# A change to a kernel

A Trainium2 kernel in raw Bass. Each change is traced through the code before it is run; then its result is given, and at the end why.

## The inputs

From the reference program:

~~~python
D_MODEL = 1024
BATCH = 1
SEQ = 256
DEPTH = 2
D_MIX = D_MODEL
D_FF = 2816
NSA_HEADS = 8
NSA_KV_GROUPS = 2
NSA_HEAD_DIM = 64
NSA_GROUP_SIZE = NSA_HEADS // NSA_KV_GROUPS
NSA_OUT = NSA_HEADS * NSA_HEAD_DIM
NSA_KV_DIM = NSA_KV_GROUPS * NSA_HEAD_DIM
CMP_BLOCK = 32
CMP_STRIDE = 16
SLC_BLOCK = 64
SLC_TOPK = 8
WINDOW = 512
Q_BLOCK = 128
POOL_WINDOWS = (2, 4, 8, 16)
POOL_GROUPS = 4
POOL_GROUP_DIM = 64
POOL_DIM = POOL_GROUPS * POOL_GROUP_DIM
GLA_HEADS = 4
GLA_KEY_DIM = 32
GLA_VAL_DIM = 64
GLA_GATE_RANK = 16
GLA_TAU = 16.0
GLA_CHUNK = 64
GLA_QK = GLA_HEADS * GLA_KEY_DIM
GLA_OUT = GLA_HEADS * GLA_VAL_DIM
IN_SPLITS = (NSA_OUT, NSA_KV_DIM, NSA_KV_DIM, NSA_KV_DIM, NSA_KV_DIM, NSA_KV_DIM, NSA_KV_DIM,
             3 * NSA_HEADS, POOL_DIM, GLA_QK, GLA_QK, GLA_OUT, GLA_GATE_RANK, GLA_OUT)
D_IN = NSA_OUT + 6 * NSA_KV_DIM + 3 * NSA_HEADS + POOL_DIM + 2 * GLA_QK + 2 * GLA_OUT + GLA_GATE_RANK
ALPHA = (2.0 * DEPTH) ** 0.25
LN_EPS = 1e-5
def setup_inputs(seed=0):
    out = dict(first_inputs(seed))
    for name, value in second_inputs(seed + 1).items():
        if name != "x":
            out[name + "_2"] = value
    return out
def setup_inputs(seed=0):
    import zlib
    import numpy as np
    out = dict(_drawn_inputs(seed))
    spreads = {}
    factors = {'cmp_pe': 3.684,
     'gla_ba': 3.363,
     'gla_norm_g': 3.501,
     'ada_b_2': 2.834,
     'ln_mix_b_2': 3.331,
     'ln_ffn_g_2': 8.388,
     'ln_ffn_b_2': 9.415,
     'mlstm_conv_b_2': 4.379,
     'mlstm_norm_w_2': 35.122,
     'mlstm_skip_2': 42.294,
     's5_lambda_re_2': 64.0,
     's5_lambda_im_2': 54.36,
     's5_b_re_2': 47.824,
     's5_b_im_2': 63.448,
     's5_c_re_2': 63.232,
     's5_c_im_2': 49.792,
     's5_log_dt_2': 40.752,
     's5_b_glu_2': 23.86,
     'ln_mix_g_2': 3.007}
    for name, (base, spread) in spreads.items():
        noise = np.random.default_rng([zlib.crc32(name.encode()), seed]).standard_normal(out[name].shape)
        drawn = base * np.exp(spread * noise) if base else spread * noise
        out[name] = __import__('jax').numpy.asarray(drawn.astype(out[name].dtype))
    for name, factor in factors.items():
        out[name] = (out[name] * factor).astype(out[name].dtype)
    return out
~~~

## The kernel

This version passes the check below. Parts that the changes do not touch are left out, as marked.

~~~python
from contextlib import ExitStack
import numpy as np
import concourse.bass as bass
from concourse import mybir
F32 = mybir.dt.float32
F32R = mybir.dt.float32r
U32 = mybir.dt.uint32
ALU = mybir.AluOpType
ACT = mybir.ActivationFunctionType
AX_X = mybir.AxisListType.X
P = 128
SEQ = 256
NT = SEQ // P
D = 1024
KD = D // P
DEPTH = 2
D_FF = 2816
CHUNK = 512
# ... lines 19 to 47 left out
SLOT = KD * CHUNK
# ... lines 49 to 102 left out
    def inc(self, name, rep=0):
        assert self.at[name] + rep * len(self.names) == self.made + 1, (name, self.names[self.made % len(self.names)])
        self.made += 1
        return self.sem, 1
    def after(self, name, rep=0):
        return self.sem, rep * len(self.names) + self.at[name]
class Panel:
    def __init__(self, slot, landed, over, before):
        self.slot, self.landed, self.over, self.before = slot, landed, over, before
# ... lines 112 to 115 left out
    def take(self, slot=None, dmas=1, over=None):
        if slot is None:
            slot = self.next
            self.next = (slot + 1) % SLOTS
        self.landed[slot][0] += 16 * dmas
        if over is None:
            self.uses[slot] += 1
            over = self.freed[slot], self.uses[slot]
        before, self.over[slot] = self.over[slot], [over, over]
        return Panel(slot, self.landed[slot][0], over, [b for i, b in enumerate(before) if b is not None and b not in before[:i]])
# ... lines 126 to 128 left out
        before, self.over[slot][at] = self.over[slot][at], over
# ... lines 130 to 132 left out
        self.place, self.landed, self.before = place, landed, before
# ... lines 134 to 142 left out
HALF = SLOT // 2
# ... lines 144 to 150 left out
def program(nc, A, out, const_at, stages, ctx):
    def sb(name, shape, dt=F32):
        return ctx.enter_context(nc.sbuf_tensor(name, shape, dt))
    def sem(name):
        return ctx.enter_context(nc.semaphore(name))
    psum = ctx.enter_context(nc.psum_tensor("psum", [P, 8, 512], F32))
    n_const = sum(n for _, n in const_at.values())
    consts = sb("consts", [P, n_const])
    def const(name):
        start, n = const_at[name]
        return consts[:, start:start + n]
    ident, ones = const("ident"), const("ones")
# ... lines 163 to 193 left out
    places = (("ring", [P, SLOTS, SLOT]), ("tail", [P, HALF]), ("xT", [P, KD, SEQ]), ("z", [P, NT, D]), ("arena", [P, ARENA]))
# ... lines 195 to 197 left out
    class Carve:
        def __init__(self, start=0, end=ARENA, of=None):
            self.at, self.end, self.of = start, end, arena if of is None else of
        def take(self, *dims, parts=P):
            n = int(np.prod(dims))
            v = self.of[0:parts, self.at:self.at + n]
            self.at += n
            assert self.at <= self.end, (self.at, self.end)
            if len(dims) == 1:
                return v
            names = "abcd"[:len(dims)]
            return v.rearrange(f"p ({' '.join(names)}) -> p {' '.join(names)}", **dict(zip(names[1:], dims[1:])))
    cv = Carve()
# ... lines 211 to 286 left out
    mlV = Events(sem("ml_dve"), ["xl0", "lo0", "xl1", "xl2", "lo1"] +
# ... lines 288 to 292 left out
                  "hs12", "hs13", "yl10", "yl11", "wl20", "wl21", "wl30", "wl31", "yl12", "yl13"])
    mlG = Events(sem("ml_pool"), ["zeros"] + [f"y{i}" for i in turned])
    S5_UNITS = 2 * KD
    def s5_pe_order():
        names = []
        for n in range(S5_UNITS + 1):
# ... lines 299 to 304 stand in the diff
                names.append(f"kb{k - 1}")
            if odd:
                names.append(f"ct{k}")
            elif k >= 2:
                names.append(f"y{k - 2}")
        return names + [f"y{KD - 1}"]
    def s5_act_order():
        names = ["bt4", "bt5"]
        for k in range(KD):
            if k + 1 < KD:
                names.append(f"phase{k + 1}")
            names.append(f"ct{k}")
            if k >= 1:
                names.append(f"kc{k - 1}")
            names.append(f"cr{k}")
            names += [f"abs{k + 1}", f"rot{k + 1}"] if k + 1 < KD else ["gelu0", "xh0"]
            if k == 0:
                names += ["bt6", "bt7"]
        return names + [f"kc{KD - 1}"]
    def s5_dve_order():
# ... lines 325 to 337 stand in the diff
                 ["ones", "bias", "up0", "up1", "up2", "gelu1", "xh1", "up3", "sig00", "sig01"] +
                 [f"up{i}" for i in range(4, 8)] + ["sig10", "sig11"])
    s5V = Events(sem("s5_dve"), ["lam_dt", "turn", "b_wide", "b_next", "angle0"] + s5_dve_order())
    s5G = Events(sem("s5_pool"), ["ct_clear"] + [n for k in range(KD) for n in (f"x{2 * k}", f"x{2 * k + 1}", f"c{k}")])
    rg = Ring(ring_freed)
    PN = {}
# ... lines 344 to 350 left out
    for st in stages:
# ... lines 352 to 373 left out
        elif st == "s5":
            for name in "sx":
                PN["s5", "scratch_" + name] = rg.take(dmas=0, over=s5P.after("y7") if name == "x" else s5G.after(f"x{S5_UNITS - 1}"))
            for i in range(4):
                PN["s5", "glu", i] = rg.take(i, over=s5P.after(("gate01", "val01", "gate11", "val11")[i]))
# ... lines 379 to 394 left out
    def place(pn, of=None):
        slot, at = divmod(pn.place, 2)
        return (ring if of is None else of)[:, slot, at * HALF:(at + 1) * HALF]
# ... lines 398 to 416 left out
    def start_sp(sp):
        sp.dma_start(ident, A["consts"][:, 0:P]).then_inc(consts_landed, 16)
# ... lines 419 to 463 left out
    def columns_act(act):
        act.wait_ge(param_cols, 4)
        act.copy(cols_a[:, :], psum[:, 0, 0:120]).then_inc(param_ready, 1)
        act.copy(cols_b[:, :], psum[:, 1, 0:110]).then_inc(param_ready, 1)
        act.copy(lam[:, :], psum[:, 2, 0:96]).then_inc(param_ready, 1)
        act.copy(pe_col[:, :, :], psum[:, 3, 0:4 * CMP_BLOCK].rearrange("p (v j) -> p v j", v=4)).then_inc(param_ready, 1)
# ... lines 470 to 480 left out
    def columns_dve(dve):
        dve.wait_ge(params_landed, NPARAM[0])
        dve.tensor_copy(lam_nat[64:96, :].rearrange("s (g p) -> s g p", g=2),
                        dt_nat[64:96, :].unsqueeze(2).to_broadcast([32, 2, S5_P])).then_inc(param_rows, 1)
    def start_pe(pe):
        pe.wait_ge(consts_landed, 16)
        for _ in range(8):
            pe.matmul(psum[:, 4, 0:P], ident, ident, start=True, stop=True)
# ... lines 489 to 491 left out
    def columns_pe(pe):
        pe.wait_ge(params_landed, NPARAM[0])
        pe.wait_ge(param_rows, 2)
        pe.transpose(psum[:, 0, 0:120], cols_a_nat[0:120, :], ident[0:120, 0:120]).then_inc(param_cols, 1)
        pe.transpose(psum[:, 1, 0:110], cols_b_nat[0:110, :], ident[0:110, 0:110]).then_inc(param_cols, 1)
        pe.transpose(psum[:, 2, 0:96], lam_nat[:, :], ident[0:96, 0:96]).then_inc(param_cols, 1)
        for v in range(4):
            last = pe.transpose(psum[:, 3, v * CMP_BLOCK:(v + 1) * CMP_BLOCK],
                                pe_nat[:, v, :, :].rearrange("j a d -> j (a d)"), ident[0:CMP_BLOCK, 0:CMP_BLOCK])
        last.then_inc(param_cols, 1)
    def turn_x(pe, q, t):
# ... lines 503 to 505 left out
        for b in range(2):
# ... lines 507 to 510 left out
            for k in range(4):
                last = pe.transpose(psum[:, 2 * t + b, k * P:(k + 1) * P],
                                    x[:, t, (4 * b + k) * P:(4 * b + k + 1) * P], ident)
            last.then_inc(x_turned, 1)
    def copy_xT_act(act, q, t):
        for b in range(2):
# ... lines 517 to 520 left out
            act.copy(dst, psum[:, i, :].rearrange("p (k n) -> p k n", k=4)).then_inc(xT_ready, 1)
    def modulate(eng, q, i):
# ... lines 523 to 525 left out
        for k in range(4):
            dst, src = xT[:, 4 * b + k, t * P:(t + 1) * P], psum[:, i, k * P:(k + 1) * P]
# ... lines 528 to 539 left out
    def split_xT_dve(dve, q, t):
        for b in range(2):
# ... lines 542 to 544 left out
            dve.tensor_tensor(xT_r[:, part[0], part[1]], psum[:, i, :].rearrange("p (k n) -> p k n", k=4),
                              xh[:, t, part[0], :], ALU.subtract).then_inc(xl_ready, 1)
# ... lines 547 to 549 left out
    def split_u_dve(dve, n, t):
        part = slice(t * P, (t + 1) * P)
        dve.wait_ge(xh_ready, NT * n + t + 1)
        dve.tensor_tensor(xT_r[:, :, part], xT[:, :, part], xh[:, t, :, :], ALU.subtract).then_inc(xl_ready, 2)
# ... lines 554 to 723 left out
        def before(self, g, lag=2):
# ... lines 725 to 747 left out
    def ffn_pe(pe, r):
# ... lines 749 to 758 left out
        def half_up(i):
            kind, c, j = half_of(i)
            low = place(PN[key, i], ring_r)
# ... lines 762 to 766 left out
            low = low.rearrange("p (k n) -> p k n", n=w)
# ... lines 768 to 839 left out
        def last_halves():
            q = [q for q in FFN_OF if FFN_OF[q] == r.n][0]
            last = range(FFN_HALVES - UPPERS, FFN_HALVES)
            for t in range(tiles):
                for i in last:
# ... lines 845 to 848 left out
                    low = place(PN[key, i], ring_r).rearrange("p (f n) -> p f n", n=D)
# ... lines 850 to 871 left out
        def half_down(i):
            f0 = half_of(i)[1]
            last_half = i == FFN_HALVES - 1
            low = place(PN[key, i], ring_r)
# ... lines 876 to 880 left out
            low = low.rearrange("p (f n) -> p f n", n=D)
# ... lines 882 to 895 left out
            for f, t, half in products:
                cols = slice(half * CHUNK, (half + 1) * CHUNK)
                mm = three(acc(t, half), r.h_parts(f, t), up_[:, f - f0, cols],
                           low[:, f - f0, cols], f == 0, f == FT - 1)
# ... lines 900 to 902 left out
        def turn(c):
            for t in range(tiles):
                g = tiles * c + t
                pe.wait_ge(h_ready, r.first + (g + 1))
                for f in range(CHUNKS[c][1] // P):
                    mm = pe.transpose(r.banks(c, t)[0][:, f * P:(f + 1) * P], h[:, g % 2, f * P:(f + 1) * P], ident)
                mm.then_inc(h_turned, 1)
        def mod(c):
# ... lines 911 to 915 left out
            if v in (2, 5):
                row = 4 * l + 2 * (v // 3) + part
                pe.matmul(dst[0:1, :], ones[:, 0:1], ada_acc[:, :], start=True, stop=False)
                pe.matmul(dst[0:1, :], ident[0:8, row:row + 1], ada_gb[:, :], start=False, stop=True).then_inc(mod_done, 1)
# ... lines 920 to 971 left out
        before = PN[r.key, "upper"][i // 2].before if r.e is None and i < UPPERS else []
# ... lines 973 to 978 left out
    def lower_dve(dve, r, i):
        raw, low = place(PN[r.key, i]), place(PN[r.key, i], ring_r)
        dve.wait_ge(upper_ready, r.halves + (i + 1))
        dve.tensor_tensor(low, raw, upper[i % UPPERS], ALU.subtract).then_inc(lower_ready, 1)
# ... lines 983 to 1040 left out
    def ffn_dve(dve, step, r):
# ... lines 1042 to 1054 left out
        def lower_h(c):
            nf = CHUNKS[c][1] // P
            for t in range(tiles):
                part = slice(4 * c, 4 * c + nf), slice(t * P, (t + 1) * P)
                dve.wait_ge(hT_ready, r.first + (tiles * c + t + 1))
                dve.tensor_tensor(r.hTl[:, part[0], part[1]],
                                  r.banks(c, t)[0][:, 0:nf * P].rearrange("p (f n) -> p f n", f=nf),
                                  r.hT[:, part[0], part[1]], ALU.subtract).then_inc(hL_ready, 1)
        has_mod = r.n is not None and r.n < 4
        for i in range(FFN_HALVES):
# ... lines 1065 to 1090 left out
                    ada(dve, step, r.n, UP_END[i], 0)
                    ada(dve, step, r.n, UP_END[i], 1)
            if r.n == 3 and "s5" in stages and i == UP_HALVES + 4:
                s5_turns_dve(dve, step)
            if r.n == 3 and "s5" in stages and i == UP_HALVES + 6:
                s5_discrete_dve(dve, step)
# ... lines 1097 to 1102 stand in the diff
            if r.last and i == 6:
                named_dve(dve, step)
            if r.last and UP_HALVES + 2 <= i < UP_HALVES + 8:
                summed_dve(dve, i - UP_HALVES - 2)
            if i in (UP_HALVES + 2, UP_HALVES + 3) and tiles == 1 and not r.last:
                gathered_dve(dve, r.e + 1, (i - UP_HALVES - 2,))
            if i in (UP_HALVES + 5, UP_HALVES + 6) and tiles == 1 and not r.last:
                gathered_lower_dve(dve, r.e + 1, (i - UP_HALVES - 5,))
    def ada(dve, step, n, c, j):
# ... lines 1112 to 1117 left out
        sums = ada_acc[:, j * (CHUNK // 2):(j + 1) * (CHUNK // 2)]
        for k in range(KD):
            src = ada_w[:, j, k, :]
            if k == 0:
                ins = dve.tensor_scalar(sums, src, cond[:, k:k + 1], None, ALU.mult)
            else:
                ins = dve.scalar_tensor_tensor(sums, src, cond[:, k:k + 1], sums, ALU.mult, ALU.add)
# ... lines 1125 to 1129 left out
    def mod_out(dve, n, c, sums):
# ... lines 1131 to 1134 left out
        if v in (2, 5):
# ... lines 1136 to 1138 left out
            dve.tensor_scalar(gate_row[0:1, j % 2, :], sums[0:1, :], 1.0, None, ALU.add).then_inc(mod_ready, 1)
        else:
            bias = cols_b[:, l * 48 + a * 4:l * 48 + a * 4 + 4]
            dve.scalar_tensor_tensor(mod_col[:, l, v, part * 4:part * 4 + 4], sums[:, 0:4],
# ... lines 1143 to 1164 left out
    cv = Carve()
# ... lines 1166 to 1199 left out
    cv = Carve(cv.at, of=arena_r)
# ... lines 1201 to 1203 left out
    out_upper = [arena_r[:, out_at + j * HALF:out_at + (j + 1) * HALF].rearrange("p (k n) -> p k n", n=CHUNK) for j in range(3)] + \
                [tail_r[:, :].rearrange("p (k n) -> p k n", n=CHUNK)]
    def out_half(l, j, of=None):
        slot = (ring if of is None else of)[:, PN["mix", l, "out", j // 2].slot, (j % 2) * HALF:(j % 2 + 1) * HALF]
# ... lines 1208 to 1218 left out
    def out_low_dve(dve, l, j):
        dve.wait_ge(*outH.after(f"w{j}", l))
        dve.tensor_tensor(out_half(l, j, ring_r), out_half(l, j), out_upper[j], ALU.subtract).then_inc(*outL.inc(f"w{j}", l))
    def bank(i):
        return psum[:, i, :]
# ... lines 1224 to 1250 left out
    def mix_acc(t):
        first = 0 if t == 0 else 6
        return psum[:, first:first + 2, :].rearrange("p b n -> p (b n)")
    def mix_pe(pe, l, q):
# ... lines 1255 to 1269 left out
        def scores(i):
# ... lines 1271 to 1274 left out
            seen = mask_r[:, 2 * P - nk:2 * P].unsqueeze(1).to_broadcast([P, nr, nk])
# ... lines 1276 to 1283 left out
        def turn_p(i):
            t, b, r0, nr, nk, at = unit(i)
            pe.wait_ge(*mixV.after(f"p{i}", l))
            for g in range(GROUPS):
                for j in range(nr):
                    for kt in range(t + 1):
                        from_, to = g * CHUNK + j * nk + kt * P, kt * nr * P + j * P
                        mm = pe.transpose(bank(at + g)[:, to:to + P], p_sb[:, i % 2, from_:from_ + P], ident)
# ... lines 1292 to 1308 left out
        def mixed(t, i, ks):
# ... lines 1310 to 1313 left out
            for k in ks:
                high, low = out_upper[2 * i + k // 4][:, k % 4, :], out_half(l, 2 * i + k // 4, ring_r)[:, k % 4, :]
# ... lines 1316 to 1560 left out
    def mix_dve(dve, step, l):
# ... lines 1562 to 1573 left out
        dve.tensor_tensor_scan(gl_b, const("gla_go"), gl_min, 0.0, ALU.mult, ALU.add).then_inc(*mixV.inc("gl_b", l))
# ... lines 1575 to 1594 left out
        for n, (of, first) in enumerate(((5, SEQ), (4, 0), (5, 0))):
# ... lines 1596 to 1664 left out
        dve.tensor_tensor(vblk[:, :, :, :].rearrange("p r g d -> p g r d"),
# ... lines 1666 to 1668 left out
                          .to_broadcast([P, GROUPS, REP, HD]), ALU.mult).then_inc(*mixV.inc("vblk", l))
# ... lines 1670 to 1712 left out
        def low_o(t):
            dve.wait_ge(*mixA.after(f"oT{t}", l))
            dve.tensor_tensor(xT_r[:, 0:REP, t * P:(t + 1) * P], bank(1 + 2 * t).rearrange("p (r n) -> p r n", r=REP),
                              xh[:, t, 0:REP, :], ALU.subtract).then_inc(*mixedL.inc(f"oT{t}", l))
# ... lines 1717 to 1757 left out
    def out_raw(i, j, of=None):
# ... lines 1759 to 1781 left out
    def out_lower_dve(dve, i, j):
        dve.wait_ge(*mlA.after(f"wh{i}{j}"))
        dve.tensor_tensor(out_raw(i, j, ring_r), out_raw(i, j), out_high(i, j), ALU.subtract).then_inc(*mlV.inc(f"wl{i}{j}"))
# ... lines 1785 to 1829 left out
    def ml_half(j, of=None):
# ... lines 1831 to 1841 left out
    def ml_lower_dve(dve, j):
        dve.wait_ge(*mlA.after(f"up{j}"))
        dve.tensor_tensor(ml_half(j, ring_r), ml_half(j), ml_upper[j % 2], ALU.subtract).then_inc(*mlV.inc(f"lo{j}"))
# ... lines 1845 to 1853 left out
    def ml_split_dve(dve, i):
        k, n = ml_part(i)
        dve.wait_ge(*mlA.after(f"xh{i}"))
        dve.tensor_tensor(xT_r[:, k, n], xT[:, k, n], ml_xh[:, k, n], ALU.subtract).then_inc(*mlV.inc(f"xl{i}"))
    def mlstm_pe(pe):
# ... lines 1859 to 1874 left out
        def first_products():
            dst, low = fill_bank("in0"), ml_half(0, ring_r)
# ... lines 1877 to 1894 left out
        for j in range(1, 2 * NP2):
            dst = fill_bank(f"in{j}")
            pe.wait_ge(*mlV.after(f"lo{j}"))
            low = ml_half(j, ring_r)
# ... lines 1899 to 2098 left out
    def mlstm_dve(dve, step):
# ... lines 2100 to 2103 left out
        def build_bd(buf, w, name):
            dve.tensor_tensor(block_diag(buf),
                              w.unsqueeze(2).to_broadcast([P, ML_T, P // QKV_BLOCK, QKV_BLOCK]),
                              const("blk4").unsqueeze(1).unsqueeze(3).to_broadcast([P, ML_T, P // QKV_BLOCK, QKV_BLOCK]),
                              ALU.mult).then_inc(*mlV.inc(name))
        for j in range(NP2):
# ... lines 2110 to 2124 left out
            if j == 6:
                for o in range(QKV_BLOCK):
                    ins = dve.tensor_scalar(ml_spread[:, o, :].rearrange("p (n i) -> p n i", i=QKV_BLOCK),
                                            const("blk4").unsqueeze(2).to_broadcast([P, P // QKV_BLOCK, QKV_BLOCK]),
                                            const("lane4")[:, o:o + 1], None, ALU.mult)
# ... lines 2130 to 2134 left out
        for o in range(QKV_BLOCK):
            by_o = qkv_w[:, :, :, o].rearrange("p i t -> p (i t)").unsqueeze(2).to_broadcast([P, 3 * ML_T, 2 * ML_HEADS])
# ... lines 2137 to 2164 left out
        dve.tensor_tensor(gts[:, :, :], bank(7)[:, 0:2 * 2 * ML_HEADS].rearrange("p (t g) -> p t g", t=NT),
                          gate_b[:, :].unsqueeze(1).to_broadcast([P, NT, 2 * ML_HEADS]), ALU.add).then_inc(*mlV.inc("gts"))
# ... lines 2167 to 2170 left out
        dve.scalar_tensor_tensor(logf[:, :, :], gts[:, :, ML_HEADS:], 0.0, logf[:, :, :], ALU.min, ALU.subtract)\
# ... lines 2172 to 2175 left out
        link(dve.tensor_tensor(ml_a[:, :, :], gts[:, :, 0:ML_HEADS], f_ps, ALU.subtract))
        for b in PN["ml", "scratch_s"].before:
            dve.wait_ge(*b)
        for t in range(NT):
            ins = dve.tensor_tensor(diag[:, t, :, :], ident.unsqueeze(1).to_broadcast([P, ML_HEADS, P]),
                                    ml_a[:, t, :].unsqueeze(2).to_broadcast([P, ML_HEADS, P]), ALU.mult)
# ... lines 2182 to 2185 left out
        causal = const("causal")[:, P:2 * P].unsqueeze(1).to_broadcast([P, ML_HEADS, P])
# ... lines 2187 to 2216 left out
        def normalized(t, ins):
# ... lines 2218 to 2223 left out
            for hh in range(ML_HEADS):
                ins = dve.tensor_scalar(hn[:, t, hh * ML_HD:(hh + 1) * ML_HD], bank(VALUE_BANKS[t * ML_HEADS + hh]),
                                        ml_mv[:, t, hh, 0:1], ml_rs[:, t, hh:hh + 1], ALU.subtract, ALU.mult)
# ... lines 2227 to 2265 left out
                pool.tensor_tensor(xc[:, own[0], own[1]], xc[:, own[0], own[1]], sz[:, own[0], own[1]], ALU.mult)\
                    .then_inc(*mlG.inc(f"y{t}{i}"))
    QUAD = 4
    TURN = 6.2831850
    PAIRS = SEQ // 2
# ... lines 2271 to 2276 stand in the diff
    c_part = cv.take(2, QUAD, 2 * S5_H)
    assert cv.at <= 3 * HALF
    sig = Carve(2 * HALF).take(2 * NT, CHUNK)
    cv = Carve(3 * HALF)
    BT = cv.take(2, 2, KD, P)
    CT = cv.take(2, 3, QUAD, 2 * S5_H)
    h_parts_end = 2 * FT * SEQ
    assert cv.at <= h_parts_end
    cv = Carve(h_parts_end)
    rot_even = cv.take(2, QUAD, PAIRS)
    phase = cv.take(QUAD, PAIRS)
    CT_next = cv.take(2, 3, QUAD, 2 * S5_H)
    glu_ones = Carve(cv.at, of=arena_r).take(P, parts=1)
    assert cv.at + P <= y_end - HALF
    glu_hi = [of.rearrange("p (k n) -> p k n", n=CHUNK) for of in
              (tail_r[:, :], arena_r[:, 3 * HALF:4 * HALF], arena_r[:, 4 * HALF:5 * HALF], arena_r[:, 0:HALF])]
    bias_hi, bias_low = arena_r[0:1, y_end:y_end + HALF], arena_r[0:1, y_end - HALF:y_end]
    y_row = y_sum[:, :, :].rearrange("p t d -> p (t d)")
    b_wide, b_next = (row.rearrange("p (a s g h) -> p a s g h", a=2, s=S5_T, g=2) for row in (y_row, arena[:, y_end:y_end + HALF]))
    z_row = z[:, :, :].rearrange("p t d -> p (t d)")
    b_nat = z_row[:, 0:1024].rearrange("p (a s h) -> p a s h", a=2, s=S5_T)
    whole_first, whole = (psum[:, b, :].rearrange("p (j n) -> p j n", n=PAIRS) for b in (3, 4))
    steps = const("steps").rearrange("p (m i) -> p i m", i=2)[:, 0, :]
    b_t1, b_t2 = [z_row[:, 1024 + 512 * i:1536 + 512 * i].rearrange("p (s h) -> p s h", s=S5_T) for i in range(2)]
    cv = Carve(ada_w_end)
    lam_dt, turn, l_mag, l_sin, l_cos, l_abs, l_kr, l_ki, l_den, l_t1, l_t2, l_mag2, l_lr, l_kr2, l_ki2 = (
        cv.take(S5_T) for _ in range(15))
# ... lines 2304 to 2311 left out
    def s5_discrete_act(act):
        act.wait_ge(*s5V.after("lam_dt"))
        act.activation(l_mag, lam_dt, ACT.Exp).then_inc(*s5A.inc("mag"))
        act.wait_ge(*s5V.after("turn"))
# ... lines 2316 to 2319 left out
        act.activation(l_mag2, lam_dt, ACT.Exp, scale=2.0).then_inc(*s5A.inc("mag2"))
    def s5_turns_dve(dve, step):
# ... lines 2322 to 2325 left out
        dve.tensor_tensor(lam_dt, l_re, l_abs, ALU.mult).then_inc(*s5V.inc("lam_dt"))
        link(dve.scalar_tensor_tensor(l_t1, l_im, 1.0 / (2.0 * np.pi), l_abs, ALU.mult, ALU.mult))
        link(dve.tensor_scalar(l_t2, l_t1, ROUND, ROUND, ALU.add, ALU.subtract))
        dve.tensor_tensor(turn, l_t1, l_t2, ALU.subtract).then_inc(*s5V.inc("turn"))
# ... lines 2330 to 2333 left out
    def s5_discrete_dve(dve, step):
# ... lines 2335 to 2339 left out
        link(dve.tensor_scalar(l_cos, l_lr, 1.0, None, ALU.subtract))
        link(dve.tensor_tensor(l_sin, l_sin, l_mag, ALU.mult))
        for out_, p_, q_, op in ((l_kr, l_re, l_im, ALU.add), (l_ki, l_im, l_re, ALU.subtract)):
# ... lines 2343 to 2346 left out
            else:
                link(dve.tensor_tensor(out_, l_t2, l_t1, ALU.subtract))
            link(dve.tensor_tensor(out_, out_, l_den, ALU.mult))
        for out_, other, op in ((l_kr2, l_ki, ALU.subtract), (l_ki2, l_kr, ALU.add)):
# ... lines 2351 to 2353 left out
    def s5_scale_b_dve(dve, step, piece):
# ... lines 2355 to 2360 left out
        kr, ki = (v.unsqueeze(2).to_broadcast([P, S5_T, S5_H]) for v in ((l_kr, l_ki), (l_kr2, l_ki2))[later])
        own = const("b_own").unsqueeze(1).unsqueeze(3).to_broadcast([P, S5_T, 2, S5_H])
        dve.tensor_tensor(b_t1, kr, b_nat[:, part, :, :], ALU.mult)
        link(dve.tensor_tensor(b_t2, ki, b_nat[:, 1 - part, :, :], ALU.mult))
        link(dve.tensor_tensor(b_t1, b_t1, b_t2, ALU.add if part else ALU.subtract))
        ins = dve.tensor_tensor(wide[:, part, :, :, :], b_t1.unsqueeze(2).to_broadcast([P, S5_T, 2, S5_H]), own, ALU.mult)
        if part == 0:
            link(ins)
        else:
            ins.then_inc(*s5V.inc(("b_wide", "b_next")[later]))
            dve.wait_ge(*s5V.after(("b_wide", "b_next")[later]))
    def s5_states():
        s, xs = (slot_of(PN["s5", name]) for name in ("scratch_s", "scratch_x"))
        return (s.rearrange("p (i a j n) -> p i a j n", i=8, a=2, j=2),
                xs.rearrange("p (i a j n) -> p i a j n", i=2, a=4, j=QUAD))
    def s5_unit(n):
        k, u = divmod(n, 2)
        return k, (rot_even, rot_odd)[k % 2][:, :, 2 * u:2 * u + 2, :], slice(2 * u, 2 * u + 2)
    def both(r):
# ... lines 2380 to 2385 stand in the diff
        sp.wait_ge(halves_used, 5 * FFN_HALVES)
        for i, part in enumerate(("re", "im")):
            src = A[f"s5_c_{part}_2"][0].rearrange("(t g) h p -> (g h) t p", g=KD)
            for copy in range(2):
                sp.dma_start(c_nat[:, i, :, copy * S5_P:(copy + 1) * S5_P], src).then_inc(c_landed, 16)
        sp.wait_ge(x_ready, NT * 8)
# ... lines 2392 to 2398 left out
    def s5_pool(pool, step):
        scanned, prods = s5_states()
        pool.wait_ge(halves_used, 5 * FFN_HALVES)
        pool.memset(CT[:, :, :, :, :], 0.0).then_inc(*s5G.inc("ct_clear"))
        for b in PN["s5", "scratch_x"].before:
            pool.wait_ge(*b)
        for n in range(S5_UNITS):
            k, r, j = s5_unit(n)
            pool.wait_ge(*s5V.after(f"scan{n}"))
            if k >= 2 and n % 2 == 0:
                pool.wait_ge(*s5P.after(f"y{k - 2}"))
            pool.tensor_tensor(prods[:, k % 2, 0:2, j, :], scanned[:, n % 8], both(r[:, 0]), ALU.mult)
            pool.tensor_tensor(prods[:, k % 2, 2:4, j, :], scanned[:, n % 8], both(r[:, 1]), ALU.mult).then_inc(*s5G.inc(f"x{n}"))
# ... lines 2412 to 2415 left out
            if k >= 1:
                pool.wait_ge(*s5G.after(f"c{k - 1}"))
# ... lines 2418 to 2420 left out
            pool.tensor_tensor(after[:, 1:3], after[:, 1:3], c_part, ALU.subtract).then_inc(*s5G.inc(f"c{k}"))
    def s5_angles(act, k):
        if k > 0:
            act.wait_ge(*s5A.after(f"rot{k - 1}"))
        for j in range(QUAD):
            turns = turn[:, QUAD * k + j:QUAD * k + j + 1]
# ... lines 2427 to 2429 left out
    def s5_angle_dve(dve, k):
        dve.wait_ge(*s5A.after(f"phase{k}"))
        dve.scalar_tensor_tensor(phase, whole if k > 0 else whole_first, ROUND, phase, ALU.subtract, ALU.subtract)\
           .then_inc(*s5V.inc(f"angle{k}"))
    def s5_rotations(act, k):
        r = (rot_even, rot_odd)[k % 2]
        act.wait_ge(*s5V.after(f"angle{k}"))
        if k >= 2:
            act.wait_ge(*s5V.after(f"w{2 * k - 3}"))
            act.wait_ge(*s5G.after(f"x{2 * k - 3}"))
# ... lines 2440 to 2443 left out
    def s5_copy_b(act, i):
        act.wait_ge(*s5P.after(f"bt{i}"))
# ... lines 2446 to 2448 left out
    def s5_act(act, step):
        def place_c(k):
            act.wait_ge(*s5P.after(f"ct{k}"))
            if k == 0:
                act.wait_ge(*s5G.after("ct_clear"))
            if k >= 2:
                act.wait_ge(*s5P.after(f"y{k - 2}"))
            for g in range(2):
                own = slice(g * S5_P, (g + 1) * S5_P)
                for v, (part, sign) in enumerate(((0, 1.0), (1, -1.0), (0, -1.0))):
                    src = bank(7)[own, part * P:(part + 1) * P].rearrange("p (j g h) -> p j g h", j=QUAD, g=2)
                    ins = act.mul(CT[own, k % 2, v, :, g * S5_H:(g + 1) * S5_H], src[:, :, g, :], sign)
            ins.then_inc(*s5A.inc(f"ct{k}"))
        def scaled_c(k):
            act.wait_ge(*s5A.after(f"ct{k}"))
            for j in range(QUAD):
                ins = act.mul(CT_next[:, k % 2, :, j, :], CT[:, k % 2, :, j, :], l_lr[:, QUAD * k + j:QUAD * k + j + 1])
            ins.then_inc(*s5A.inc(f"cr{k}"))
        def copy_kernel(k):
            act.wait_ge(*s5P.after(f"kb{k}"))
# ... lines 2469 to 2493 left out
        glu_upper_act(act, 3, s5G.after(f"x{S5_UNITS - 1}"))
        gate_sig(act, 0, 0)
        gate_sig(act, 0, 1)
        glu_upper_act(act, 4, s5P.after("gate01"))
        glu_upper_act(act, 5, None)
        glu_upper_act(act, 6, s5P.after("val01"))
        glu_upper_act(act, 7, None)
        gate_sig(act, 1, 0)
    def gelu(act, half):
        k1 = KD // 2 * (half + 1)
        act.wait_ge(*s5V.after(f"y{k1 - 1}"))
# ... lines 2505 to 2508 left out
    def glu_place(i, of):
        pn = PN["s5", "glu", i // 2]
        return of[:, pn.slot, (i % 2) * HALF:(i % 2 + 1) * HALF].rearrange("p (k n) -> p k n", n=CHUNK)
# ... lines 2512 to 2518 left out
    def glu_lower_dve(dve, i):
        dve.wait_ge(*s5A.after(f"up{i}"))
        dve.tensor_tensor(glu_place(i, ring_r), glu_place(i, ring), glu_high(i), ALU.subtract).then_inc(*s5V.inc(f"low{i}"))
    def gate_sig(act, h_, t):
        act.wait_ge(*s5P.after(f"gate{h_}{t}"))
        act.wait_ge(*s5G.after(f"c{KD - 1}"))
        act.activation(sig[:, 2 * h_ + t, :], glu_sum(2 * h_, t), ACT.Sigmoid).then_inc(*s5A.inc(f"sig{h_}{t}"))
    def s5_dve(dve, step):
        scanned, _ = s5_states()
        def skip_u(k):
            dve.wait_ge(*s5P.after(f"y{k}"))
            steps_of = xT[:, k, :].rearrange("p (m i) -> p m i", i=2)
            dve.scalar_tensor_tensor(steps_of, steps_of, col_a("s5_d", k),
# ... lines 2532 to 2567 stand in the diff
            dve.tensor_tensor(xT_r[:, part, :], xT[:, part, :], glu_xh[:, part, :], ALU.subtract).then_inc(*s5V.inc(f"xl{half}"))
        low_x(0)
        skip_u(KD - 2)
        glu_lower_dve(dve, 0)
        skip_u(KD - 1)
        low_x(1)
        glu_lower_dve(dve, 1)
        dve.wait_ge(*s5A.after("bias"))
        dve.tensor_tensor(bias_low, z_row[0:1, :], bias_hi, ALU.subtract).then_inc(*s5V.inc("bias_low"))
# ... lines 2577 to 2583 left out
    def gated_dve(dve, step, h_, t):
# ... lines 2585 to 2591 left out
        dve.wait_ge(*s5P.after(f"val{h_}{t}"))
# ... lines 2593 to 2595 left out
    def s5_turn_b_pe(pe):
        pe.wait_ge(*s5V.after("angle0"))
# ... lines 2598 to 2606 left out
    def turn_b(pe, i):
        half, which = divmod(i, 4)
        for k in range(4):
            s0 = QUAD * (4 * half + k)
            mm = pe.transpose(bank(turned_b(i))[:, k * P:(k + 1) * P],
                              (b_wide, b_next)[which // 2][:, which % 2, s0:s0 + QUAD, :, :].rearrange("p s g h -> p (s g h)"),
                              ident)
        mm.then_inc(*s5P.inc(f"bt{i}"))
# ... lines 2615 to 2617 left out
    def s5_pe(pe):
# ... lines 2619 to 2622 left out
        def outputs(k):
            pe.wait_ge(*s5G.after(f"x{2 * k + 1}"))
            if k < 2:
                pe.wait_ge(*s5A.after("bt7"))
            else:
                pe.wait_ge(*s5V.after(f"y{k - 2}"))
            even, odd = (bank(6 - k % 2)[:, i * PAIRS:(i + 1) * PAIRS] for i in range(2))
            for i, v in enumerate((0, 1, 1, 2)):
                for j in range(QUAD):
# ... lines 2632 to 2634 left out
            pe.wait_ge(*s5G.after(f"c{k}"))
            for i, v in enumerate((0, 1, 1, 2)):
                for j in range(QUAD):
                    mm = pe.matmul(odd[channels(j), :], CT_next[:, k % 2, v, j, :], prods[:, k % 2, i, j, :],
                                   start=False, stop=True, skip_group_check=True)
            mm.then_inc(*s5P.inc(f"y{k}"))
        def turn_c(k):
            if k == 0:
                pe.wait_ge(c_landed, 16 * 4)
                pe.wait_ge(*s5V.after("k_zero"))
            elif k == 1:
                pe.wait_ge(*s5A.after("ct0"))
            for i in range(2):
                mm = pe.transpose(bank(7)[:, i * P:(i + 1) * P], c_nat[:, i, k, :], ident)
            mm.then_inc(*s5P.inc(f"ct{k}"))
        def same_step(k):
            pe.wait_ge(*s5A.after(f"ct{k}"))
            if k >= 1:
                pe.wait_ge(*s5A.after(f"kc{k - 1}"))
            for part in range(2):
                for j in range(QUAD):
                    mm = pe.matmul(bank(7)[channels(j), SEQ + 32 * j:SEQ + 32 * j + 32],
                                   b_wide[:, part, QUAD * k + j, :, :].rearrange("p g h -> p (g h)"), CT[:, k % 2, part, j, :],
                                   start=part == 0, stop=part == 1)
            mm.then_inc(*s5P.inc(f"kb{k}"))
# ... lines 2660 to 2666 stand in the diff
                for j in range(2):
                    rows_ = channels(2 * u + j)
                    pe.matmul(driven(n)[:, i, j, :], BT[rows_, 0, i, k, :], x_at[rows_, k, 0, :], start=True, stop=True)
                for j in range(2):
                    rows_ = channels(2 * u + j)
# ... lines 2672 to 2682 stand in the diff
                        pe.wait_ge(*s5A.after(f"bt{i - 2}"))
                    turn_b(pe, i)
            if (odd or n == S5_UNITS) and k >= 1:
                same_step(k - 1)
            if odd:
                turn_c(k)
            elif k >= 2:
                outputs(k - 2)
        def value(p, t, half, x_low, w_low, first=False):
            of = xT_r if x_low else glu_xh
            w = glu_place(2 * p + half, ring_r) if w_low else glu_high(2 * p + half)
            for k in range(KD // 2):
                pe.matmul(glu_sum(p, t), of[:, KD // 2 * half + k, t * P:(t + 1) * P], w[:, k, :],
                          start=first and k == 0, stop=False)
        def biased(p, t):
            h_, is_value = divmod(p, 2)
            c0 = (1 - is_value) * D + h_ * CHUNK
            pe.wait_ge(*s5V.after("bias_low"))
            pe.matmul(glu_sum(p, t), glu_ones, bias_hi[:, c0:c0 + CHUNK], start=False, stop=False)
            pe.matmul(glu_sum(p, t), glu_ones, bias_low[:, c0:c0 + CHUNK], start=False, stop=True)\
              .then_inc(*s5P.inc(f"{('gate', 'val')[is_value]}{h_}{t}"))
        pe.wait_ge(*s5V.after("scan14"))
# ... lines 2705 to 2708 left out
        pe.wait_ge(*s5V.after("xl0"))
# ... lines 2710 to 2712 left out
        pe.wait_ge(*s5V.after("low0"))
# ... lines 2714 to 2718 left out
        pe.wait_ge(*s5V.after("xl1"))
        for t in range(NT):
            value(0, t, 1, True, False)
        pe.wait_ge(*s5V.after("low1"))
# ... lines 2723 to 2725 left out
        for p, tiles in ((1, (0, 1)), (2, (0,)), (3, (0,)), (2, (1,)), (3, (1,))):
            for t in tiles:
# ... lines 2728 to 2731 left out
                for half in range(2):
                    pe.wait_ge(*s5V.after(f"low{2 * p + half}"))
# ... lines 2734 to 2741 left out
    def route_pe(pe, q):
# ... lines 2743 to 2754 left out
        pe.matmul(bank(6)[:, 0:EXPERTS], const("upto"), r_sel[:, 0, :], start=True, stop=True)
        pe.matmul(bank(6)[:, EXPERTS:2 * EXPERTS], ones, r_sel[:, 0, :], start=True, stop=False)
        pe.matmul(bank(6)[:, EXPERTS:2 * EXPERTS], const("upto"), r_sel[:, 1, :], start=False, stop=True)
# ... lines 2758 to 2764 left out
    def route_dve(dve, step):
# ... lines 2766 to 2768 left out
        def largest(values, v, one):
            link(dve.tensor_reduce(v, values, AX_X, ALU.max))
            link(dve.tensor_tensor(r_eq, values, v.to_broadcast(wide), ALU.is_ge))
            link(dve.scalar_tensor_tensor(r_eq, numbers, -float(EXPERTS), r_eq, ALU.add, ALU.mult))
            link(dve.tensor_reduce(r_at, r_eq, AX_X, ALU.min))
            link(dve.scalar_tensor_tensor(one, numbers, -float(EXPERTS), r_at.to_broadcast(wide), ALU.add, ALU.is_equal))
        numbers = const("experts").unsqueeze(1).to_broadcast(wide)
# ... lines 2776 to 2785 left out
        dve.tensor_tensor(r_e, r_v2, r_v1, ALU.subtract).then_inc(routed, 1)
# ... lines 2787 to 2792 left out
        link(dve.tensor_scalar(r_rank[:, :, 0:EXPERTS], r_cum, 1.0, None, ALU.subtract))
# ... lines 2794 to 2800 left out
        dve.tensor_tensor(r_g1, r_one, r_w1.to_broadcast(wide), ALU.mult)
        link(dve.tensor_tensor(r_g2, r_two, r_w2.to_broadcast(wide), ALU.mult))
        dve.tensor_tensor(expert_gate[:, :, :], r_g1, r_g2, ALU.add).then_inc(moe_added, 1)
        dve.wait_ge(moe_added, 1)
    def named_dve(dve, step):
# ... lines 2806 to 2808 left out
        numbers = const("experts").unsqueeze(1).to_broadcast(wide)
# ... lines 2810 to 2821 left out
    def pick_dve(dve, e):
        slots = const("steps")[:, 0:P]
# ... lines 2824 to 2827 left out
    def spread_dve(dve):
        slots = const("steps")[:, 0:P]
# ... lines 2830 to 2832 left out
    def index_pe(pe, e):
        pe.wait_ge(pick_ready, e + 1)
        for t in range(NT):
            mm = pe.matmul(bank(7)[:, 0:1], pick[:, t, :], const("token")[:, t:t + 1], start=t == 0, stop=t == NT - 1)
# ... lines 2837 to 2844 left out
    def turn_rows(pe, e):
        pe.wait_ge(rows_landed, 16 * e)
        for k in range(KD):
            mm = pe.transpose(bank(6 + k // 4)[:, (k % 4) * P:(k % 4 + 1) * P], x_rows[:, k * P:(k + 1) * P], ident)
# ... lines 2849 to 2869 left out
    def gathered_lower_dve(dve, e, parts=(0, 1)):
        for part in parts:
            ks = slice(4 * part, 4 * part + 4)
            dve.wait_ge(xgh_ready, 2 * e + part + 1)
            dve.tensor_tensor(xgl[:, ks, :], xu[:, ks, :], xg[:, ks, :], ALU.subtract).then_inc(xg_ready, 1)
    def turn_spread(pe):
        pe.wait_ge(spread_ready, 1)
        pe.wait_ge(xg_ready, 2 * EXPERTS)
        for t in range(NT):
            mm = pe.transpose(bank(6)[:, t * P:(t + 1) * P], spread[:, t, :], ident)
# ... lines 2880 to 2948 left out
    def last_dve(dve, step):
# ... lines 2950 to 2952 left out
        def added(t, half):
            part = z[:, t, half * 512:(half + 1) * 512]
            dve.wait_ge(last_scattered, NT * half + t + 1)
            link(dve.scalar_tensor_tensor(part, bank((6, 4)[half] + t), late_gate[:, t, EXPERTS:EXPERTS + 1], part,
                                          ALU.mult, ALU.add))
# ... lines 2958 to 2975 left out
        for half in range(2):
            cols = slice(half * 512, (half + 1) * 512)
            dve.wait_ge(half_copied, 2 * EXPERTS + (half + 1))
            dve.tensor_tensor(y_low[:, cols], y_scaled[:, cols], y_part[:, cols], ALU.subtract).then_inc(half_lowered, 1)
# ... lines 2980 to 3070 left out
        for st, earlier, later in zip(stages, [""] + stages, stages[1:] + [""]):
# ... lines 3072 to 3151 left out
        for st, earlier, later in zip(stages, [""] + stages, stages[1:] + [""]):
# ... lines 3153 to 3220 left out
        for st, earlier, later in zip(stages, [""] + stages, stages[1:] + [""]):
# ... lines 3222 to 3279 left out
~~~

## The check

Each version is built for the chip and then run in the instruction-level simulator with its race detector on. The run must end, and the outputs must be finite and agree with the reference within bounds. A version can fail by a data race, a semaphore race, a deadlock, NaN or inf, wrong values, a read of memory that it has not written, or a refusal by the build. The simulator fills memory that was never written with NaN and refuses most reads of bytes that still belong to an earlier tile. The race detector takes semaphore waits and drains, with what follows from them, as order. Queue order serves between TensorE's matmuls and transposes, except in the row-tile case below; on another engine it does not order a compute instruction's write after an earlier compute instruction's read, whatever the distance. It also counts as data races, when nothing orders them, two engines on one PSUM bank and 32-partition quadrant, reads included; two matmuls from different row tiles of one tiling mode into one bank and quadrant; and two Pool instructions in which different Q7 cores both read or both write the same 16 partitions, the cores being counted from each operand's start partition. A wait on an engine's compute instruction covers its earlier compute instructions. Most reads of SBUF or PSUM bytes last written under another tensor's name are refused, padding included.

## Change 1, to the kernel above

~~~diff
--- before.py
+++ after.py
@@ -299,6 +299,8 @@
             k, odd = divmod(n, 2)
             if n < S5_UNITS:
                 names.append(f"bu{n}")
+            if n > 0:
+                names.append(f"sum{n - 1}")
             if n in (0, 2):
                 names += [f"bt{4 + n}", f"bt{5 + n}"]
             if (odd or n == S5_UNITS) and k >= 1:
@@ -325,13 +327,14 @@
         names = ["k_zero"]
         for n in range(S5_UNITS):
             k, odd = divmod(n, 2)
-            names += [f"w{n}", f"in{n}"]
+            names.append(f"w{n}")
             if odd and k + 1 < KD:
                 names.append(f"angle{k + 1}")
-            names.append(f"scan{n}")
+            if n > 0:
+                names.append(f"scan{n - 1}")
             if odd and k >= 2:
                 names.append(f"y{k - 2}")
-        return names + ["xl0", f"y{KD - 2}", "low0", f"y{KD - 1}", "xl1", "low1", "bias_low"] + [f"low{i}" for i in range(2, 8)]
+        return names + [f"scan{S5_UNITS - 1}", "xl0", f"y{KD - 2}", "low0", f"y{KD - 1}", "xl1", "low1", "bias_low"] + [f"low{i}" for i in range(2, 8)]
     s5P = Events(sem("s5_pe"), [f"bt{i}" for i in range(4)] + s5_pe_order() +
                  ["gate00", "gate01", "val00", "val01", "gate10", "val10", "gate11", "val11"])
     s5A = Events(sem("s5_act"), ["dt", "mag", "abs", "cos", "mag2", "phase0", "abs0", "rot0"] + [f"bt{i}" for i in range(4)] + s5_act_order() +
@@ -1097,6 +1100,7 @@
             if r.n == 4 and "s5" in stages and UP_HALVES + 4 <= i < UP_HALVES + 8:
                 s5_scale_b_dve(dve, step, i - UP_HALVES - 4)
             if r.n == 4 and "s5" in stages and i == UP_HALVES + 8:
+                dve.tensor_scalar(minus, ident, -1.0, None, ALU.mult)
                 s5_angle_dve(dve, 0)
             if i == 4 * 4 and tiles == 1 and not r.last:
                 index_dve(dve, r.e + 1)
@@ -2271,6 +2275,8 @@
     rot_odd = Carve().take(2, QUAD, PAIRS)
     glu_xh = Carve(HALF, of=arena_r).take(KD, SEQ)
     c_nat = Carve(HALF).take(2, KD, P)
+    by_sin = Carve(HALF // 2).take(2, 2, 2, PAIRS)
+    minus = const("gla_keep")
     cv = Carve(2 * HALF)
     by_cos = cv.take(2, 2, 2, PAIRS)
     kernel_0 = cv.take(2, P)
@@ -2380,6 +2386,8 @@
         return r.unsqueeze(1).to_broadcast([P, 2, 2, PAIRS])
     def driven(n):
         return psum[:, 2 * (n % 2):2 * (n % 2) + 2, 0:SEQ].rearrange("p j (a n) -> p a j n", a=2)
+    def added(n):
+        return psum[:, 2 * (n % 2):2 * (n % 2) + 2, SEQ:2 * SEQ].rearrange("p j (a n) -> p a j n", a=2)
     def lam_of(v, k, n):
         return v[:, QUAD * k:QUAD * (k + 1)].unsqueeze(1).unsqueeze(3).to_broadcast([P, n, QUAD, 2 * S5_H])
     def s5_sp(sp):
@@ -2532,36 +2540,36 @@
                                      bank(6 - k % 2)[:, 0:SEQ].rearrange("p (i m) -> p m i", i=2),
                                      ALU.mult, ALU.add)\
                .then_inc(*s5V.inc(f"y{k}"))
+        def scan(n):
+            dve.wait_ge(*s5P.after(f"sum{n}"))
+            if n >= 8:
+                dve.wait_ge(*s5G.after(f"x{n - 8}"))
+            for jj in range(2):
+                state = 2 * n + jj
+                mag = l_mag2[:, state:state + 1].to_broadcast([P, PAIRS])
+                for i in range(2):
+                    ins = dve.tensor_tensor_scan(scanned[:, n % 8, i, jj, :], mag, added(n)[:, 1 - i, jj, :], 0.0, ALU.mult, ALU.add)
+            ins.then_inc(*s5V.inc(f"scan{n}"))
         for b in PN["s5", "scratch_s"].before:
             dve.wait_ge(*b)
         dve.wait_ge(*s5A.after("bt3"))
         dve.memset(bank(7)[:, SEQ:SEQ + P], 0.0).then_inc(*s5V.inc("k_zero"))
         for n in range(S5_UNITS):
             (k, r, _), bu = s5_unit(n), driven(n)
-            cosines = by_cos[:, n % 2]
             dve.wait_ge(*s5P.after(f"bu{n}"))
             if n % 2 == 0:
                 dve.wait_ge(*s5A.after(f"rot{k}"))
             if n >= 2:
-                dve.wait_ge(*s5V.after(f"in{n - 2}"))
-            dve.tensor_tensor(cosines, bu, both(r[:, 0]), ALU.mult)
-            dve.tensor_tensor(bu, bu, both(r[:, 1]), ALU.mult).then_inc(*s5V.inc(f"w{n}"))
-            dve.wait_ge(*s5V.after(f"w{n}"))
-            dve.tensor_tensor(bu[:, 1], cosines[:, 0], bu[:, 1], ALU.add)
-            dve.tensor_tensor(bu[:, 0], cosines[:, 1], bu[:, 0], ALU.subtract).then_inc(*s5V.inc(f"in{n}"))
+                dve.wait_ge(*s5P.after(f"sum{n - 2}"))
+            dve.tensor_tensor(by_cos[:, n % 2], bu, both(r[:, 0]), ALU.mult)
+            dve.tensor_tensor(by_sin[:, n % 2], bu, both(r[:, 1]), ALU.mult).then_inc(*s5V.inc(f"w{n}"))
             if n % 2 and k + 1 < KD:
                 s5_angle_dve(dve, k + 1)
-            dve.wait_ge(*s5V.after(f"in{n}"))
-            if n >= 8:
-                dve.wait_ge(*s5G.after(f"x{n - 8}"))
-            for jj in range(2):
-                state = QUAD * k + 2 * (n % 2) + jj
-                mag = l_mag2[:, state:state + 1].to_broadcast([P, PAIRS])
-                for i in range(2):
-                    ins = dve.tensor_tensor_scan(scanned[:, n % 8, i, jj, :], mag, bu[:, 1 - i, jj, :], 0.0, ALU.mult, ALU.add)
-            ins.then_inc(*s5V.inc(f"scan{n}"))
+            if n > 0:
+                scan(n - 1)
             if n % 2 and k >= 2:
                 skip_u(k - 2)
+        scan(S5_UNITS - 1)
         def low_x(half):
             part = slice(KD // 2 * half, KD // 2 * (half + 1))
             dve.wait_ge(*s5A.after(f"xh{half}"))
@@ -2660,7 +2668,7 @@
         def inputs(n):
             k, u = divmod(n, 2)
             if n >= 2:
-                pe.wait_ge(*s5V.after(f"scan{n - 2}"))
+                pe.wait_ge(*s5V.after(f"w{n - 2}"))
             if n == KD:
                 pe.wait_ge(*s5A.after("bt7"))
             for i in range(2):
@@ -2672,11 +2680,22 @@
                     mm = pe.matmul(driven(n)[:, i, j, 1:PAIRS], BT[rows_, 1, i, k, :], x_at[rows_, k, 1, 0:PAIRS - 1],
                                    start=False, stop=True, skip_group_check=True)
             mm.then_inc(*s5P.inc(f"bu{n}"))
+        def sums(n):
+            pe.wait_ge(*s5V.after(f"w{n}"))
+            if n >= 2:
+                pe.wait_ge(*s5V.after(f"scan{n - 2}"))
+            for j in range(2):
+                for a in range(2):
+                    pe.matmul(added(n)[:, a, j, :], ident, by_cos[:, n % 2, 1 - a, j, :], start=True, stop=False)
+                    mm = pe.matmul(added(n)[:, a, j, :], ident if a else minus, by_sin[:, n % 2, a, j, :], start=False, stop=True)
+            mm.then_inc(*s5P.inc(f"sum{n}"))
         pe.wait_ge(*s5A.after("bt3"))
         for n in range(S5_UNITS + 1):
             k, odd = divmod(n, 2)
             if n < S5_UNITS:
                 inputs(n)
+            if n > 0:
+                sums(n - 1)
             if n in (0, 2):
                 for i in (4 + n, 5 + n):
                     if n == 2:
~~~

### Trace

1. The diff, hunk by hunk.
- PE event list: adds `sum{n-1}` after `bu{n}`, for n = 1..16.
- DVE event list: drops `in{n}`, moves `scan{n-1}` after `w{n}` and `angle{k+1}`, and puts `scan15` after the loop.
- FFN hook: adds a DVE write of `minus` before `s5_angle_dve(dve, 0)`.
- Carves: adds `by_sin` in the arena at HALF//2, and `minus` over the constant `gla_keep`.
- `added(n)`: banks 2*(n%2) and +1, columns 256 to 511. `driven(n)` has the same banks, columns 0 to 255.
- `s5_dve`: products go to `by_cos` and `by_sin`; `scan(n)` reads `added(n)` one unit late.
- `inputs(n)`: waits for `w{n-2}` instead of `scan{n-2}`.
- `sums(n)`: new PE matmuls on `ident`, `minus` and the two product buffers.
- PE loop: calls `sums(n-1)` after `inputs(n)`.

2. Do the event lists match the issue order? PE at n=0: bu0, bt4, bt5, ct0 later at n=1. At n=1: bu1, sum0, ct0. At n=2: bu2, sum1, bt6, bt7, and at k=1 even no output. At n=3: bu3, sum2, kb0, ct1. At n=16: sum15, kb7, y6, then y7. The code calls inputs, sums, turn_b, same_step, then turn_c or outputs, so it agrees. DVE at n=1: w1, angle1, scan0; at n=5: w5, angle3, scan4, y0; after the loop scan15, then xl0. The code issues in that order, so the assertion in `inc` holds.

3. Is the arithmetic kept? The old code made bu[1] = cos[0] + sin[1] and bu[0] = cos[1] - sin[0]. For a=1 the sum is ident·by_cos[0] plus ident·by_sin[1]. For a=0 it is ident·by_cos[1] plus minus·by_sin[0], with `minus` equal to -ident. Both agree. The scan still takes index 1-i, and `state = 2 * n + jj` equals QUAD*k + 2*(n%2) + jj.

4. Where does `by_sin` lie? SLOT is 8*512 = 4096 and HALF is 2048. `rot_odd` takes 2*4*128 = 1024 words, from 0 to 1023. `by_sin` takes 2*2*2*128 = 1024 words, from 1024 to 2047. `c_nat` and `glu_xh` start at 2048. The arena_r[0:HALF] panel is written by `glu_upper_act(act, 3, s5G.after(f"x{S5_UNITS - 1}"))`; x15 follows scan15, which follows sum15, the last read of `by_sin`. The first DVE write follows bu0, hence earlier PE work. Those bytes are safe against the uses printed.

5. Who writes `minus`, and who reads it? DVE writes it before angle0, and the first reader, `sums(0)`, waits for w0, a later DVE event. That covers the write. Remaining readers of `gla_keep` are in left-out lines, so nothing can be said about them. Operands are SBUF fp32 for both sides of the matmul and PSUM for the output, which is legal.

6. Product buffer reuse: at n=2 DVE waits for sum0 before overwriting parity 0, and PE read parity 0 in `sums(0)`. At n=15 it waits for sum13. That wait replaces the removed wait on in{n-2} properly.

7. Accumulation bits: `sums(n)` starts with start=True in the same bank as `driven(n)`. By the Trainium skill's PSUM page that clears the bits of the whole bank but not the data. The input group of unit n is already finished, and each (a, j) pair of matmuls is closed before the next start. No partial sum is lost.

8. Can the chain deadlock? PE at n: inputs(n) needs w{n-2}; sums(n-1) needs w{n-1} and scan{n-3}. DVE at n: needs bu{n} and sum{n-2} for w{n}, then sum{n-1} for scan{n-1}. At n=1, PE finishes inputs(1), then sums(0) after w0; DVE passes w1, then scan0. At n=5, skip_u(0) needs y0, which PE issues at n=4 after x1, hence after scan1. No cycle appears in the printed waits.

9. Banks now. What orders PE's writes to `driven(n+1)` against DVE's read of `added(n-1)`? They have the same parity. Take n=1. DVE issues w1, then angle1 (after phase1), then `scan(0)`, which reads `added(0)`, banks 0 and 1, columns 256 to 511, all 128 partitions. PE, after `sums(0)`, runs turn_c(0), with waits on c_landed and k_zero, then `inputs(2)`. Its wait is `pe.wait_ge(*s5V.after(f"w{n - 2}"))`, that is w0, already met before `sums(0)`. It then writes `driven(2)`, banks 0 and 1, columns 0 to 255, output over all partitions.

10. Does any other wait stand between them? k_zero precedes w0 on DVE. `scan(0)` waits for sum0 only, which precedes inputs(2) on PE. Neither side waits for the other: PE's first wait for scan0 is in `sums(2)`, after inputs(3). The removed wait was `scan{n-2}`, which would have closed exactly this. Different columns do not help: the skill's PSUM page counts collisions by bank and 32-partition quadrant.

11. A middle trip: n=7. DVE runs scan(6) on banks 0 and 1; PE after sums(6) runs same_step(2) and turn_c(3), waiting for ct2 and kc1 on ScalarE, then inputs(8) with w6 (n == KD adds bt7). None of those follows scan6. Last: inputs(15) waits for w13, while scan(13) comes after w14; between are sums(13) and outputs(5), which waits for x11, c5 and y3. Nothing there follows scan13 either. The pair is unordered throughout.

12. Other bank pairs: w{n} reads parity n while PE does sums(n-1) on parity n-1, so they are apart. sums(n) waits for w{n} and scan{n-2} of its parity, so those are ordered. Only the inputs-against-scan pair is open.

13. Weighing. Order of events, values, space and buffer reuse hold. The moved wait in `inputs` leaves PE writing banks 0 and 1 while the delayed scan reads them, first at inputs(2) against scan(0). No semaphore orders the pair on any schedule, so the race detector should report a PSUM bank conflict before any output is compared.

Verdict before the run: it fails with a data race (chance of passing: 4 in 100).

### Result

The version failed with a data race.

~~~text
PsumBankConflict: PSUM bank conflict (core 0): DVE READ(psum) and the earlier PE WRITE(psum) both use PSUM bank 0, partitions 0-31, and nothing orders them: the earlier instruction is PE instruction #7015 and engine DVE is only synchronized with PE instructions through #7006.
Prior Instruction I-15351 :  PE Matmult out=[dt.float32@psum_set+129:[[4096, 128], [1, 127]]] in=[dt.float32@xT_set+257:[[2048, 32], [2, 127]], dt.float32@arena_set+9344:[[18480, 32], [1, 128]]] start_tensor_calc=False stop_tensor_calc=True tile_size=(32, 128) tile_position=(0, 0) 
Current Instruction I-6351 : DVE TensorScalarPtr wait:S[s5_pe]>=9 out=[dt.float32@ring_set+8192:[[16384, 128], [1, 128]]] in=[dt.float32@arena_set+18272:[[18480, 128], [0, 128]], 0, dt.float32@psum_set+384:[[4096, 128], [1, 128]]] op0=AluOpType.mult reverse0=False op1=AluOpType.add reverse1=False apply_transpose=False is_tensor_scalar_addr=False is_scalar_tensor_tensor=True is_tensor_tensor_scan=True negate_second_output=False 
~~~

## Trying a fix

Steps 9 and 10 found it. `s5_pe`>=9 is `sum0`, so DVE's read at psum_set+384 is `scan(0)`. PE's write at psum_set+129 with xT_set+257 is `inputs(2)`. The line waiting for `w{n - 2}` set it off; `inputs` must wait for `scan{n - 2}`.

~~~diff
--- before.py
+++ after.py
@@ -2669,5 +2669,5 @@
             k, u = divmod(n, 2)
             if n >= 2:
-                pe.wait_ge(*s5V.after(f"w{n - 2}"))
+                pe.wait_ge(*s5V.after(f"scan{n - 2}"))
             if n == KD:
                 pe.wait_ge(*s5A.after("bt7"))
~~~

The wait puts every `inputs(n)` after the last read of `added(n - 2)`, and `scan{n - 2}` also follows `w{n - 2}`. No cycle appears: DVE issues that scan after `w{n - 1}`, needing only `bu{n - 1}` and `sum{n - 2}`, both issued on PE before `inputs(n)`. Event counts and space stay. The risk is a fault hidden in left-out lines, such as the first GLU banks after `scan14` or other users of `gla_keep`; it looks small. Chance of passing: 89 in 100.

The patched version passed the check.

The run confirms that waiting for `scan{n - 2}` ends the conflict and that no deadlock follows; the patched version was not run on a chip. It cures the fault and gives up the overlap of `inputs(n)` with `scan(n - 2)`. The forecast's "needing only `bu{n - 1}` and `sum{n - 2}`" is false: on the way to that scan DVE also waits for `rot` or `phase` events and, where the scan's unit `n - 2` is 8 or more, for `x{n - 10}`.

## Why change 1 failed

The deciding rule, one bank and 32-partition quadrant for two engines whatever the columns, comes from the check's description and the Trainium skill's PSUM page. Before the change, `pe.wait_ge(*s5V.after(f"scan{n - 2}"))` in `inputs` protected these banks.

The bytes are disjoint, but a chip would be harmed when the accesses overlap: the PSUM page has `PSUM_COLLISION` and mostly wrong data for the colliding reader. Chip not run.

The trace in hindsight. The forecast of the trace was right. Steps 9 and 10 decided it, and they hold. Step 5 left other readers of `gla_keep` open because those lines are left out; the patched version keeps `minus` in that place and passes. Step 8's deadlock question is not settled by the failing run; the patched version, whose `inputs` wait is tighter, runs to its end.

To carry over. When a PSUM read is delayed by one pipeline unit and the producer's wait is loosened, check each bank that the delayed read shares with the producer's next write, even where the columns are disjoint.
